# A change to a kernel

A Trainium2 kernel in raw Bass. Each change is traced through the code before it is run; then its result is given, and at the end why.

## The inputs

From the reference program:

~~~python
D_MODEL = 1024
BATCH = 1
SEQ = 512
DEPTH = 1
N_HEADS = 8
QK_NOPE_DIM = 64
QK_ROPE_DIM = 32
V_HEAD_DIM = 64
Q_LORA_RANK = 256
KV_LORA_RANK = 128
ATTN_WIDTH = N_HEADS * V_HEAD_DIM
CONV_WIDTH = 512
CONV_K = 3
N_BRANCH = 2
BRANCH_WIDTH = 512
D_FF = 2816
N_SUB = 3
ROPE_THETA = 10000.0
Q_BLOCK = 128
EPS = 1e-6
IN_COLS = Q_LORA_RANK + KV_LORA_RANK + QK_ROPE_DIM + 3 * CONV_WIDTH + N_BRANCH * D_MODEL
GRID_W = 64
CTX_LEN = 256
D_FOURIER = 256
FOURIER_GROUPS = 4
D_CONV = 256
CONV_WIDTH_2 = 31
N_NA_HEADS = 8
NA_HEAD_DIM = 64
D_NA = N_NA_HEADS * NA_HEAD_DIM
WIN_ROWS = 8
WIN_COLS = 16
QKV_START = D_FOURIER + 2 * D_CONV
KV_START = QKV_START + D_NA
D_IN = QKV_START + 3 * D_NA
D_MIX = D_FOURIER + D_CONV + D_NA
D_FF_2 = 4 * D_MODEL
N_MOD = 6
RMS_EPS = 1e-6
LN_EPS = 1e-5
_drawn_inputs = setup_inputs
def setup_inputs(seed=0):
    out = dict(first_inputs(seed))
    for name, value in second_inputs(seed + 1).items():
        if name != "x":
            out[name + "_2"] = value
    return out
def setup_inputs(seed=0):
    import zlib
    import numpy as np
    out = dict(_drawn_inputs(seed))
    spreads = {}
    factors = {'b_ada': 2.979,
     'q_a_norm': 8.0,
     'kv_a_norm': 8.0,
     'q_norm_nope': 8.0,
     'k_norm_nope': 8.0,
     'q_norm_rope': 8.0,
     'k_norm_rope': 8.0,
     'norm1_g_2': 4.511,
     'conv_dw_b_2': 30.781,
     'conv_norm_g_2': 20.909,
     'conv_norm_b_2': 49.707,
     'conv_pw_b_2': 44.007,
     'na_rpb_2': 8.0,
     'norm2_g_2': 3.664}
    for name, (base, spread) in spreads.items():
        noise = np.random.default_rng([zlib.crc32(name.encode()), seed]).standard_normal(out[name].shape)
        drawn = base * np.exp(spread * noise) if base else spread * noise
        out[name] = __import__('jax').numpy.asarray(drawn.astype(out[name].dtype))
    for name, factor in factors.items():
        out[name] = (out[name] * factor).astype(out[name].dtype)
    return out
~~~

## The kernel

This version passes the check below. Parts that the changes do not touch are left out, as marked.

~~~python
import numpy as np
import concourse.bass as bass
from concourse import mybir
from contextlib import ExitStack, contextmanager
F32 = mybir.dt.float32
F32R = mybir.dt.float32r
I32 = mybir.dt.int32
ALU = mybir.AluOpType
ACT = mybir.ActivationFunctionType
AX = mybir.AxisListType
P = 128
D = 1024
KC = D // P
S = 512
TT = S // P
CTX = 256
FF = 2816
EPS, LN_EPS = 1e-6, 1e-5
H = 8
DN, DR, DV = 64, 32, 64
# ... lines 21 to 23 left out
COLS, ROWS = 64, 8
WIN = 16
# ... lines 26 to 35 left out
DH = 64
# ... lines 37 to 40 left out
RING = 4
LEAD = 3
# ... lines 43 to 51 left out
U_GATE = U_CONV + 12
U_BRANCH = U_GATE + 16
# ... lines 54 to 57 left out
U_OUT2 = U_IN2 + 18
# ... lines 59 to 68 left out
        self.sem, self.n, self.it, self.per, self.start = sem, 0, None, 0, 0
    def enter(self, it, per):
        self.it, self.per, self.start = it, per, self.n
    def leave(self, times):
        assert self.n == self.start + self.per, (self.sem, self.n, self.start, self.per)
        self.n, self.it = self.start + self.per * times, None
# ... lines 75 to 78 left out
def loop(eng, times, *tallies):
    if times == 1:
        yield 0
        return
    with eng.Fori(0, times) as it:
        for t, per in tallies:
            t.enter(it, per)
        yield it
        for t, per in tallies:
            t.leave(times)
def block_pair_kernel(nc, a, out):
    with ExitStack() as ctx:
# ... lines 91 to 100 left out
        X = sb("X", [P, KC * S])
        H_HI = sb("H_HI", [P, KC * S], F32R)
        H_LO = sb("H_LO", [P, KC * S], F32R)
# ... lines 104 to 107 left out
        A_HI = sb("A_HI", [P, KC * S], F32R)
        A_LO = sb("A_LO", [P, KC * S], F32R)
# ... lines 110 to 124 left out
        SQ = sb("SQ", [P, 2 * S])
        UN = sb("UN", [P, 2 * S])
        NRM = sb("NRM", [P, 4 * S], over=where["SQ"])
        RINV = sb("RINV", [P, S])
# ... lines 129 to 139 left out
        GATES = sb("GATES", [P, 2 * KC * S], over=scratch)
# ... lines 141 to 143 left out
        QTOK = sb("QTOK", [P, TT * H * DQ], over=scratch + 2 * KC * S * 4)
        KTOK = sb("KTOK", [P, TT * H * DQ], over=where["QTOK"] + TT * H * DQ * 4)
        KRF = sb("KRF", [P, S], over=where["QTOK"])
        V = sb("V", [P, TT * H * DV], over=where["QTOK"])
# ... lines 148 to 203 left out
        PT2 = sb("PT2", [P, 4 * S], over=where["H_LO"] + 4 * S * 4)
        assert where["PT2"] + 4 * S * 4 <= where["H_LO"] + KC * S * 4
        PROB2 = sb("PROB2", [P, 4 * S], over=where["SQ"])
# ... lines 207 to 216 left out
        bank = [ctx.enter_context(nc.psum_tensor(f"bank{i}", [P, S], F32)) for i in range(8)]
# ... lines 218 to 222 left out
        strip_done = sem("strip_done")
        bank_free = sem("bank_free")
# ... lines 225 to 258 left out
        dve_seq = sem("dve_seq")
# ... lines 260 to 279 left out
        neg_ready = sem("neg_ready")
        exp_done = sem("exp_done")
# ... lines 282 to 286 left out
        olo_ready = sem("olo_ready")
# ... lines 288 to 320 left out
        ft_act = sem("ft_act")
# ... lines 322 to 335 left out
        def chunk(t, k, n=S):
            return t[:, bass.ds(k * n, n)]
        def heads(t):
            return t.rearrange("p (h d) -> p h d", h=H)
        def soft_pair(p, i):
            return STAT[:, 160 + p % 2 * 6 + 2 * i:160 + p % 2 * 6 + 2 * i + 2]
# ... lines 342 to 407 left out
        def _(sp):
            def load_strip(u, slot, src):
                dst = strip_of(RAW, slot)[:, 0:src.shape[1] * src.shape[2]]
                sp.wait_ge(lo_ready, u + 1)
                sp.dma_start(dst.rearrange("p (k n) -> p k n", k=src.shape[1]), src).then_inc(raw_in[slot], 16)
            def load_gem(slot, src):
                dst = GBUF[:, slot * KC * GEM:(slot + 1) * KC * GEM].rearrange("p (k n) -> p k n", k=KC)
                sp.dma_start(dst, src).then_inc(gem_in[slot], 16)
# ... lines 416 to 422 left out
            def load_ffn(u, f, seq, w13, w2, src):
                for part, (c0, chunks) in enumerate(FFN_PARTS):
                    ups, tile_up, downs, tile_down = GEM_PLAN[f][part]
                    per = up_turn(ups, chunks)
                    def turn(it):
# ... lines 428 to 492 left out
            for part in (0, 2, 1):
                u = U_CONV + 4 * (0, 2, 1)[part]
                for m in range(4):
                    if part == 0 and m == 3:
                        sp.wait_ge(strip_done, U_LATENT + RING + RING)
                    load_strip(u + m, m, w_in[:, :, i3 + part * CW + m * P:i3 + part * CW + (m + 1) * P])
                if part == 0:
                    sp.wait_ge(strip_done, U_LATENT + RING)
# ... lines 501 to 510 left out
            for s, col in enumerate(IN2_COLS):
                load_strip(U_IN2 + s, (U_IN2 + s) % RING, w_in2[:, :, col:col + P])
                if s == 8:
                    sp.wait_ge(strip_done, U_IN2 + 1 + RING)
# ... lines 515 to 577 left out
        def _(pe):
            def wait_strip(u):
                pe.wait_ge(lo_ready, u + (1 + RING))
                pe.wait_ge(bank_free, u + 1)
            def products(dst, slot, blocks, hi, lo, n, cols=P, first=True, last=True):
                for i, (b, k) in enumerate(blocks):
                    w_hi = W_HI[:, slot * STRIP + b * cols:slot * STRIP + (b + 1) * cols]
                    w_lo = W_LO[:, slot * STRIP + b * cols:slot * STRIP + (b + 1) * cols]
                    x_hi, x_lo = hi[:, k * n:(k + 1) * n], lo[:, k * n:(k + 1) * n]
                    pe.matmul(dst, w_hi, x_hi, start=first and i == 0, stop=False)
                    pe.matmul(dst, w_hi, x_lo, start=False, stop=False)
                    mm = pe.matmul(dst, w_lo, x_hi, start=False, stop=last and i == len(blocks) - 1)
                return mm
            def strip(u, slot, hi, lo, chunks=KC, n=S, cols=P, each=None):
                wait_strip(u)
                for k in range(chunks):
                    if each is not None:
                        pe.wait_ge(each[0], each[1] + k + 1)
                    mm = products(bank[slot][0:cols, 0:n], slot, [(k, k)], hi, lo, n, cols,
                                  first=k == 0, last=k == chunks - 1)
                mm.then_inc(strip_done, 1)
            def strips(u0, count, hi, lo, chunks=KC, n=S, each=None):
                with loop(pe, count // RING) as it:
                    for j in range(RING):
                        strip(it * RING + (u0 + j), (u0 + j) % RING, hi, lo, chunks, n, each=each if j == 0 else None)
            def narrow_strip(u, slot, hi, lo):
# ... lines 604 to 610 left out
                mm.then_inc(strip_done, 1)
            def first_strips(u0, hi, lo, each):
# ... lines 613 to 615 left out
                for k in range(KC):
# ... lines 617 to 622 left out
                    for s, cut in zip(slots, at):
                        mm = pe.matmul(bank[s][:, :], W_HI[:, cut], chunk(lo, k), start=False, stop=k == KC - 1)
                        if k == KC - 1:
                            mm.then_inc(strip_done, 1)
            def begin(u0, hi, lo, each):
# ... lines 628 to 647 left out
                for s in range(RING):
                    products(bank[s][:, :], s, [(KC - 1, KC - 1)], hi, lo, S, first=False).then_inc(strip_done, 1)
            def new_strips(u0, count, hi, lo, each):
                first_strips(u0, hi, lo, each)
                strip(u0 + LEAD, (u0 + LEAD) % RING, hi, lo)
                strips(u0 + RING, count - RING, hi, lo)
# ... lines 654 to 656 left out
            pe.sem_inc(strip_done, RING)
            def keep_warm(count, b=7):
                for _ in range(count):
                    pe.matmul(bank[b][:, 0:P], IDENT[:, :], ONES[:, :], start=True, stop=True)
            def stat(b=4, warm=4):
# ... lines 662 to 664 left out
                keep_warm(warm)
# ... lines 666 to 669 left out
            def spread(warm=4):
                keep_warm(warm)
# ... lines 672 to 676 left out
                keep_warm(2 * warm)
            def fold(c0, c1, tiles):
                pe.wait_ge(gem_done, tiles)
                for r in range(4):
                    mm = pe.matmul(bank[5][32 * r:32 * r + 32, c0:c1], SUM32[:, :],
                                   FOLDED[:, 4 * c0 + r:4 * c1:4], start=True, stop=True)
# ... lines 683 to 687 left out
            def ffn(u, after_up, after_down):
                for i, (_, chunks) in enumerate(FFN_PARTS):
                    if u == U_FFN0:
                        begin(u, H_HI, H_LO, normed())
                        strips(u + RING, 2 * chunks - RING, H_HI, H_LO)
                    elif i == 0:
                        new_strips(u, 2 * chunks, H_HI, H_LO, normed())
                    else:
                        strips(u, 2 * chunks, H_HI, H_LO)
                    u += 2 * chunks
                    after_up[i]()
# ... lines 699 to 705 stand in the diff
                    if p < pairs:
                        scores(p, lambda i: pe.wait_ge(exp_done, n0 + 2 * p - 3 + i) if p >= 2 else None)
                    meanwhile(p)
                    if 0 <= p - 2 < pairs:
                        m = p - 2
                        for i in range(2):
                            pe.wait_ge(prob_ready, n0 + 2 * m + i + 1)
                            if m >= 1:
                                pe.wait_ge(pt_ready, n0 + 2 * m - 1 + i)
                            for k in range(keys(m)):
# ... lines 716 to 721 stand in the diff
                        pe.wait_ge(pt_ready, n0 + 2 * m + 2)
                        if c >= 2 and j == 0:
                            pe.wait_ge(olo_ready, c0 + c - 1)
                        for k in range(keys(m)):
                            for i in range(2):
                                at = (m % 2 * 2 + i) * S + k * P
# ... lines 728 to 736 stand in the diff
                first_strips(U_LATENT, H_HI, H_LO, normed())
                narrow_strip(U_LATENT + 3, (U_LATENT + 3) % RING, H_HI, H_LO)
                strips(U_CONV, 4, H_HI, H_LO)
                pe.wait_ge(lat_sq, 3)
                pe.matmul(bank[4][:, :], ONES[:, :], SQ[:, 0:S], start=True, stop=False)
# ... lines 742 to 747 left out
                strips(U_CONV + 4, 8, H_HI, H_LO)
# ... lines 749 to 765 left out
                strips(U_GATE, 2 * KC, H_HI, H_LO)
# ... lines 767 to 776 left out
                pe.wait_ge(bank_free, U_BRANCH + RING)
                def scores(p, free):
# ... lines 779 to 784 left out
                def make_values(step):
                    if step != 1:
                        return
                    for n in range(2 * H, 2 * H + TT):
                        t = n - 2 * H
                        pe.wait_ge((turn_act, turn_dve)[n % 2], n // 2 - 1)
                        pe.matmul(bank[4 + n % 4][:, :], CKVT[:, t * P:(t + 1) * P],
# ... lines 792 to 806 stand in the diff
                pe.wait_ge(ctx_ready, 2)
                for i, b in enumerate((4, 6, 7, 5)):
                    if b == 5:
                        pe.wait_ge(ctx_mod, 1)
                    for k in (2 * i, 2 * i + 1):
                        for t in range(2):
                            mm = pe.transpose(bank[b][:, k % 2 * CTX + t * P:k % 2 * CTX + (t + 1) * P],
                                              CTOK[:, t * D + k * P:t * D + (k + 1) * P], IDENT[:, :])
                    mm.then_inc(ctx_turned, 1)
            def mixer2():
                pe.wait_ge(clo_ready, KC)
                strips(U_CTX, 4, C_HI, C_LO, n=CTX)
                stat(warm=0)
                strip(U_CTX + 4, U_CTX % RING, C_HI, C_LO, n=CTX)
                spread(warm=0)
                for j in range(1, 4):
                    strip(U_CTX + 4 + j, (U_CTX + j) % RING, C_HI, C_LO, n=CTX)
# ... lines 824 to 845 left out
                pe.wait_ge(bank_free, U_OUT2 + RING)
# ... lines 847 to 850 left out
                for t in range(2):
                    pe.wait_ge((vw_act, vw_dve)[t], 3)
                    for c in range(4):
                        mm = pe.transpose(bank[4 + t][:, c * P:(c + 1) * P], VTC[:, c * CTX + t * P:c * CTX + (t + 1) * P],
# ... lines 855 to 887 left out
                                       start=t + c == 0, stop=t + c == TT)
                mm.then_inc(ln_sum, 1)
                over_tokens(1)
                turn_biases(range(6, H))
                pe.wait_ge(ln_inv, 1)
                for t in range(TT):
                    mm = pe.matmul(bank[4][:, t * P:(t + 1) * P], LNR[:, TT + t:TT + t + 1].to_broadcast([P, P]), IDENT[:, :],
                                   start=True, stop=True)
                mm.then_inc(ln_sum, 1)
                pe.wait_ge(ft_act, 1)
                def make_outputs(step):
                    if step == 1:
                        pe.wait_ge(bias_ready, H)
                        pe.wait_ge(act_ready, 2)
                        for i, (w, x) in enumerate(((PW, ACC), (WF, FT))):
                            for m in range(2):
                                for c in range(2):
                                    mm = pe.matmul(bank[4 + 2 * i + m][:, :], w[:, (2 * c + m) * P:(2 * c + m + 1) * P], chunk(x, c),
                                                   start=c == 0, stop=c == 1)
                                mm.then_inc(mix_done, 1)
                        pe.wait_ge(mixed, 6)
                    if step == 3:
                        pe.wait_ge(mixed, 8)
                def scores(p, free):
                    c, j = p // TT, p % TT
                    free(1)
                    if p == 0:
                        pe.wait_ge(ft_dve, 1)
                    for part in range(2):
                        for i in range(2):
                            head = slice(DH * i, DH * i + DH)
                            if part:
                                key = KT2[head, c * KEYS + S:(c + 1) * KEYS]
                            else:
                                key = KT2[head, c * KEYS:c * KEYS + S].rearrange("p (r c) -> p r c", r=ROWS)[:, :, NEAR[j]:NEAR[j] + KW]
                            mm = pe.matmul(bank[p % 2 * 2 + i][:, part * CTX:(part + 1) * CTX],
                                           Q2[head, c * S + j * P:c * S + (j + 1) * P], key, start=True, stop=True)
                    mm.then_inc(score_done, 2)
                def values(h, j, k):
# ... lines 927 to 934 stand in the diff
                for part in range(MLP_PARTS):
                    u = U_MLP + 2 * KC * part
                    if part == 0:
                        new_strips(u, KC, H_HI, H_LO, normed())
                    else:
                        strips(u, KC, H_HI, H_LO)
                    if part < MLP_PARTS - 1:
                        strips(u + KC, KC, A_HI, A_LO, each=widened(KC))
                        continue
                    strips(u + KC, RING, A_HI, A_LO, each=widened(KC))
                    for j in range(RING, KC):
                        strip(u + KC + j, (u + j) % RING, A_HI, A_LO)
# ... lines 947 to 1013 left out
        def _(act):
            def split_hi(u, slot, turn):
                act.wait_ge(raw_in[slot], turn * 16 + 16)
                act.wait_ge(strip_done, u + 1)
                act.activation(strip_of(W_HI, slot), strip_of(RAW, slot), ACT.Copy).then_inc(hi_ready, 1)
# ... lines 1019 to 1022 left out
            silu, ahi, un = Tally(silu_ready), Tally(ahi_ready), Tally(un_ready)
            std, nhi, hsum = Tally(stat_ready), Tally(nhi_ready), Tally(head_sum)
            def square(k, j):
                act.activation(SQ[:, j * S:(j + 1) * S], chunk(X, k), ACT.Square).then_inc(sq_ready, 1)
# ... lines 1027 to 1029 left out
            def norm(shift, between=None):
                for k in range(KC):
                    act.wait_ge(un_ready, un.add())
# ... lines 1033 to 1036 left out
            def ffn_up(u0, chunks):
                def turn(it, u0, c0, split=0):
                    for p in range(2):
# ... lines 1040 to 1043 left out
                        act.wait_ge(strip_done, it * RING + (g + 1 + RING))
                        act.activation(SG[:, p * S:(p + 1) * S], bank[g % RING][:, :], ACT.Silu).then_inc(silu_ready, 1)
                        act.wait_ge(bank_free, it * RING + (g + 2 + RING))
                        act.activation(chunk(A_HI, it * 2 + (c0 + p)), HF[:, p * S:(p + 1) * S], ACT.Copy).then_inc(ahi_ready, 1)
                if u0 == U_FFN0:
                    turn(0, u0, 0, split=1)
                    with loop(act, chunks // 2 - 1) as it:
                        turn(it, u0 + RING, 2)
                else:
                    with loop(act, chunks // 2) as it:
                        turn(it, u0, 0)
            def down(u0, squares=None):
# ... lines 1056 to 1065 left out
                with loop(act, KC // RING) as it:
                    for j in range(RING):
                        split_next(u0, it, j)
            def attend(turn, keys, prob, pt, output, meanwhile):
                pairs = TT * H // 2
                p0, n0 = turn * pairs, turn * 2 * pairs
                for p in range(pairs + 4):
                    if 0 <= p - 2 < pairs:
                        m = p - 2
                        if m >= 2:
                            act.wait_ge(pv_done, p0 + m - 1)
                        for i in range(2):
                            act.wait_ge(prob_turned, n0 + 2 * m + i + 1)
                            act.activation(chunk(pt, m % 2 * 2 + i)[:, 0:keys(m)], bank[4 + i][:, 0:keys(m)], ACT.Copy).then_inc(pt_ready, 1)
                    if p < pairs:
                        for i in range(2):
                            act.wait_ge(neg_ready, n0 + 2 * p + i + 1)
                            act.activation(chunk(prob, p % 2 * 2 + i)[:, 0:keys(p)], bank[p % 2 * 2 + i][:, 0:keys(p)], ACT.Exp,
                                           bias=soft_pair(p, 0)[:, i:i + 1], accum_out=soft_pair(p, 1)[:, i:i + 1]).then_inc(exp_done, 1)
                    if p == 1:
                        meanwhile()
                    if p >= 7 and (p - 3) % TT == 0:
                        c = (p - 3) // TT - 1
                        act.wait_ge(pv_done, p0 + (c + 1) * TT)
                        output(c, bank[6 + c % 2][:, :]).then_inc(ohi_ready, 1)
            def mixer1():
                token_rms()
# ... lines 1093 to 1103 left out
                act.activation(RINV[:, :], bank[5][:, :], ACT.Sqrt, bias=CONST[:, 0:1], scale=1.0 / KR).then_inc(lat_std, 1)
                with loop(act, 2) as it:
# ... lines 1106 to 1121 left out
                with loop(act, TT, (hsum, 1)) as t:
# ... lines 1123 to 1125 left out
                    for j in range(RING):
                        split_next(U_GATE, t, j)
                        act.wait_ge(strip_done, t * RING + (U_GATE + j + 1 + RING))
                        act.activation(chunk(GATES, t * RING + j), bank[(U_GATE + j) % RING][:, :],
# ... lines 1130 to 1139 left out
                def values():
                    for n in range(2 * H, 2 * H + TT, 2):
                        act.wait_ge(turned, n + 1)
                        act.activation(chunk(V, n - 2 * H), bank[4 + n % 4][:, :], ACT.Copy).then_inc(turn_act, 1)
# ... lines 1144 to 1151 left out
            def mixer2():
                act.wait_ge(gem_done, T_2)
                def context_strip(s):
                    split_next(U_CTX, 0, s)
                    act.wait_ge(strip_done, U_CTX + s + 1 + RING)
                    dst = KT2[:, s * KEYS + S:(s + 1) * KEYS] if s < 4 else chunk(VTC, s - 4, CTX)
                    act.activation(dst, bank[(U_CTX + s) % RING][:, 0:CTX], ACT.Copy).then_inc(bank_free, 1)
# ... lines 1159 to 1166 left out
                for s in range(len(IN2_COLS)):
# ... lines 1168 to 1170 left out
                    if s in (2, 4):
                        act.wait_ge(strip_done, u + 1 + RING)
# ... lines 1173 to 1176 left out
                    if s >= 6:
                        act.wait_ge(strip_done, u + 1 + RING)
                        part, c = (s - 6) // 4, (s - 6) % 4
# ... lines 1180 to 1213 left out
                act.activation(by_token(chunk(FT, 0)), by_residue(bank[0][:, :]), ACT.Copy).then_inc(ft_act, 1)
# ... lines 1215 to 1230 left out
            def mlp():
                token_rms()
                norm(M_2 + 3 * KC)
                for part in range(MLP_PARTS):
                    u = U_MLP + 2 * KC * part
                    with loop(act, KC // RING) as it:
                        for j in range(RING):
                            split_next(u, it, j)
                            act.wait_ge(strip_done, it * RING + (u + j + 1 + RING))
# ... lines 1240 to 1252 left out
            def copy_x(n):
                act.wait_ge(x_turned, n + 1)
                act.activation(chunk(X, X_ORDER[n]), bank[X_ORDER[n]][:, :], ACT.Copy).then_inc(x_act, 1)
# ... lines 1256 to 1281 left out
            for k in range(KC):
                act.wait_ge(un_ready, un.add())
# ... lines 1284 to 1295 left out
            for i, (_, chunks) in enumerate(FFN_PARTS):
# ... lines 1297 to 1308 left out
                if i == 1:
                    for k in range(KC):
                        act.wait_ge(ctx_full, k + 1)
                        act.activation(chunk(C_HI, k, CTX), chunk(HF, k % 4, CTX), ACT.Copy).then_inc(chi_ready, 1)
# ... lines 1313 to 1321 left out
        def _(dve):
            seq = Tally(dve_seq)
            def after(ins):
                ins.then_inc(dve_seq, 1)
                dve.wait_ge(dve_seq, seq.add())
# ... lines 1327 to 1345 left out
            def gem_tile(slot, vec, at):
                g = GBUF[:, slot * KC * GEM:(slot + 1) * KC * GEM]
                acc = GACC[:, 0:GEM], GACC[:, GEM:]
                for k in range(KC):
                    if k < 2:
                        ins = dve.tensor_scalar(acc[k], g[:, k * GEM:(k + 1) * GEM], CSIL[:, vec + k:vec + k + 1], None, ALU.mult)
                    else:
                        dve.wait_ge(dve_seq, seq.add(0) - 1)
# ... lines 1354 to 1356 left out
                    ins.then_inc(dve_seq, 1)
                    seq.add()
                dve.wait_ge(dve_seq, seq.add(0))
# ... lines 1360 to 1363 left out
            def gem_step(slot, seq_no, vec, at, also=None):
                dve.wait_ge(gem_in[slot], gem_of[slot].add(16))
# ... lines 1366 to 1369 left out
                gem_tile(slot, vec, at).then_inc(gem_done, 1)
# ... lines 1371 to 1383 left out
            def norm(factor, shift, between=None):
                dve.wait_ge(rinv_ready, rinv.add())
                start = h_own.n
                def normed(k):
                    if k >= 4:
                        dve.wait_ge(h_ready, start + k - 3)
                    dve.scalar_tensor_tensor(out=chunk(NRM, k % 4), in0=chunk(X, k), scalar=AMOD[:, factor + k:factor + k + 1],
                                             in1=bank[4][:, :], op0=ALU.mult, op1=ALU.mult).then_inc(un_ready, 1)
# ... lines 1392 to 1402 left out
            def ffn_up(u0, chunks, ups, seq_no, vec, tile, also):
# ... lines 1404 to 1406 left out
                def turn(it, skip=False):
                    for c in range(per):
# ... lines 1409 to 1413 left out
                        dve.wait_ge(strip_done, it * 2 * per + (g + 2 + RING))
                        dve.tensor_tensor(HF[:, p * S:(p + 1) * S], SG[:, p * S:(p + 1) * S], bank[(g + 1) % RING][:, :],
                                          ALU.mult).then_inc(bank_free, 2)
# ... lines 1417 to 1419 left out
                        dve.tensor_tensor(chunk(A_LO, it * per + c), HF[:, p * S:(p + 1) * S],
                                          chunk(A_HI, it * per + c).bitcast(F32), ALU.subtract).then_inc(alo_ready, 1)
                        if ups and c < GEM_RING:
                            gem_step(c, it * GEM_RING + (seq_no + c), vec, tile(it, c), also if c % 2 else None)
                if u0 == U_FFN0:
                    turn(0, skip=True)
                    for it in range(1, chunks // per):
                        turn(it)
                else:
                    with loop(dve, chunks // per, (silu, per), (ahi, per), (alo_own, per), *gem) as it:
                        turn(it)
            def down(u0, gate, gate0, seq_no=0, vec=None, tile=None, gem_at=()):
                def turn(it, strips):
                    for j in strips:
                        split_next(u0, it, j)
                        dve.wait_ge(strip_done, it * RING + (u0 + j + 1 + RING))
                        dve.scalar_tensor_tensor(out=chunk(X, it * RING + j), in0=bank[(u0 + j) % RING][:, :],
                                                 scalar=gate[:, bass.ds(it * RING + (gate0 + j), 1)],
                                                 in1=chunk(X, it * RING + j), op0=ALU.mult, op1=ALU.add).then_inc(bank_free, 1)
                        if u0 + KC == STRIPS:
                            dve.wait_ge(bank_free, u0 + j + 1 + RING)
                            dve.tensor_scalar(chunk(YT, j), chunk(X, j), COL1[:, V_FIN + j:V_FIN + j + 1], None,
                                              ALU.mult).then_inc(y_ready, 1)
# ... lines 1443 to 1445 left out
                if gem_at or u0 + KC == STRIPS:
                    turn(0, range(KC))
                else:
                    with loop(dve, KC // RING) as it:
                        turn(it, range(RING))
            def ffn(u, f, seq_no, vec, gate0, also, after_up, after_down):
                for part, (_, chunks) in enumerate(FFN_PARTS):
                    ups, tile_up, downs, tile_down = GEM_PLAN[f][part]
                    ffn_up(u, chunks, ups, seq_no, vec, tile_up, also)
                    after_up[part]()
                    u, seq_no = u + 2 * chunks, seq_no + ups
                    down(u, GHALF, gate0, seq_no, vec, tile_down, GEM_AFTER if downs else ())
                    after_down[part]()
                    u, seq_no = u + KC, seq_no + downs
            def attend(turn, keys, masked, prob, output, meanwhile):
                pairs = TT * H // 2
                p0, n0, c0 = turn * pairs, turn * 2 * pairs, turn * H // 2
                def maximum(p, i):
                    dve.tensor_reduce(soft_pair(p, 0)[:, i:i + 1], bank[p % 2 * 2 + i][:, 0:keys(p)], AX.X, ALU.max,
                                      negate=True).then_inc(neg_ready, 1)
                def normalized(m, i):
                    probs = chunk(prob, m % 2 * 2 + i)[:, 0:keys(m)]
                    dve.tensor_scalar(probs, probs, soft_pair(m, 2)[:, i:i + 1], None, ALU.mult).then_inc(prob_ready, 1)
                for p in range(pairs + 4):
                    if turn == 0:
                        for i in range(2):
                            if p < pairs:
                                dve.wait_ge(score_done, n0 + 2 * p + i + 1)
                                after(masked(p, i, bank[p % 2 * 2 + i]))
                                maximum(p, i)
                            if 0 <= p - 1 < pairs:
                                dve.wait_ge(exp_done, n0 + 2 * (p - 1) + i + 1)
                                after(dve.reciprocal(soft_pair(p - 1, 2)[:, i:i + 1], soft_pair(p - 1, 1)[:, i:i + 1]))
                                normalized(p - 1, i)
                    else:
                        if p < pairs:
                            dve.wait_ge(score_done, n0 + 2 * p + 2)
                            for i in range(2):
                                masked(p, i, bank[p % 2 * 2 + i]).then_inc(dve_seq, 1)
                                seq.add()
                            for i in range(2):
                                dve.wait_ge(dve_seq, seq.add(0) - 1 + i)
                                maximum(p, i)
                        if 0 <= p - 1 < pairs:
                            dve.wait_ge(exp_done, n0 + 2 * (p - 1) + 2)
                            after(dve.reciprocal(soft_pair(p - 1, 2), soft_pair(p - 1, 1)))
                            for i in range(2):
                                normalized(p - 1, i)
                    if p == 1:
                        meanwhile()
                    if p >= 7 and (p - 3) % TT == 0:
                        c = (p - 3) // TT - 1
                        dve.wait_ge(ohi_ready, c0 + c + 1)
                        output(c, bank[6 + c % 2][:, :]).then_inc(olo_ready, 1)
            def mixer1():
                token_factors()
                norm(A_1 + KC, 24)
                for j in range(4):
                    split_next(U_LATENT, 0, j)
                    dve.wait_ge(strip_done, U_LATENT + j + 1 + RING)
# ... lines 1506 to 1511 left out
                for j in range(4):
                    split_next(U_CONV, 0, j)
                    dve.wait_ge(strip_done, U_CONV + j + 1 + RING)
# ... lines 1515 to 1517 left out
                after(dve.reciprocal(RINV[:, :], RINV[:, :]))
                for k in range(2):
                    after(dve.scalar_tensor_tensor(out=chunk(CQT, k), in0=chunk(CQT, k), scalar=COL1[:, V_QA + k:V_QA + k + 1],
                                                   in1=UN[:, S:2 * S], op0=ALU.mult, op1=ALU.mult))
                after(dve.scalar_tensor_tensor(out=CKVT[:, :], in0=CKVT[:, :], scalar=COL1[:, V_KVA:V_KVA + 1],
                                               in1=RINV[:, :], op0=ALU.mult, op1=ALU.mult))
# ... lines 1524 to 1526 left out
                for j in range(4):
                    split_next(U_CONV + 4, 0, j)
                    dve.wait_ge(strip_done, U_CONV + 4 + j + 1 + RING)
                    ins = dve.tensor_tensor(ub[j][:, CK - 1:], bank[(U_CONV + j) % RING][:, :], chunk(XV, j), ALU.mult)
# ... lines 1531 to 1533 left out
                    after(dve.tensor_scalar(chunk(XV, j), ub[j][:, 0:S], taps[0], None, ALU.mult))
                    for t in range(1, CK):
                        after(dve.scalar_tensor_tensor(out=chunk(XV, j), in0=ub[j][:, t:t + S], scalar=taps[t],
                                                       in1=chunk(XV, j), op0=ALU.mult, op1=ALU.add))
# ... lines 1538 to 1555 left out
                for j in range(4):
                    split_next(U_CONV + 8, 0, j)
                    dve.wait_ge(strip_done, U_CONV + 8 + j + 1 + RING)
                    dve.tensor_tensor(chunk(XV, j), bank[(U_CONV + j) % RING][:, :], chunk(XV, j), ALU.mult).then_inc(bank_free, 1)
# ... lines 1560 to 1573 left out
                def scaled(x, inv, w):
                    after(dve.tensor_tensor(x, x, over_features(inv, x.shape[2]), ALU.mult))
                    after(dve.tensor_tensor(x, x, over_heads(w, x.shape[1]), ALU.mult))
                def rotated(x, t, tmp):
# ... lines 1578 to 1581 left out
                    dve.tensor_tensor(m[0], x1, cos, ALU.mult)
                    dve.tensor_tensor(m[1], x2, sin, ALU.mult)
                    dve.tensor_tensor(m[2], x2, cos, ALU.mult)
                    after(dve.tensor_tensor(m[3], x1, sin, ALU.mult))
                    dve.tensor_tensor(x1, m[0], m[1], ALU.subtract)
                    after(dve.tensor_tensor(x2, m[2], m[3], ALU.add))
                with loop(dve, TT, (seq, 14), (hsq, 3), (hstd, 2)) as t:
# ... lines 1589 to 1592 left out
                    dve.tensor_reduce(STAT[:, 0:H], heads(TQ0[:, :])[:, :, 0:DN], AX.X, ALU.add)
                    dve.tensor_reduce(STAT[:, H:2 * H], TQ1[:, 0:H * DN].rearrange("p (h d) -> p h d", h=H), AX.X, ALU.add)
                    dve.tensor_reduce(STAT[:, 2 * H:3 * H], heads(TQ0[:, :])[:, :, DN:], AX.X, ALU.add)
                    dve.tensor_reduce(STAT[:, 3 * H:3 * H + 1], TQ1[:, H * DN:H * DN + DR], AX.X, ALU.add).then_inc(head_sum, 1)
# ... lines 1597 to 1601 left out
                    rotated(q[:, :, DN:], t, RINV[:, :])
# ... lines 1603 to 1612 left out
                def values():
                    for n in range(2 * H + 1, 2 * H + TT, 2):
                        dve.wait_ge(turned, n + 1)
                        dve.tensor_copy(chunk(V, n - 2 * H), bank[4 + n % 4][:, :]).then_inc(turn_dve, 1)
                def masked(p, i, scores):
                    own = scores[:, p % TT * P:(p % TT + 1) * P]
                    return dve.tensor_tensor(own, own, CAUSAL[:, :], ALU.add)
                attend(0, lambda p: (p % TT + 1) * P, masked, PROB,
                       lambda c, src: dve.tensor_tensor(chunk(A_LO, c), src, chunk(A_HI, c).bitcast(F32), ALU.subtract), values)
                with loop(dve, KC // RING, (seq, 2 * RING)) as it:
                    for j in range(RING):
# ... lines 1624 to 1631 stand in the diff
                        dve.tensor_tensor(chunk(H_LO, it * RING + j), un, chunk(H_HI, it * RING + j).bitcast(F32),
                                          ALU.subtract).then_inc(mlo_ready, 1)
                down(U_OUT, MOD, 40)
            def mixer2():
                for s in range(4):
                    split_next(U_CTX, 0, s)
# ... lines 1638 to 1646 left out
                def convolve(count):
                    for c, t in taps[:count]:
                        tap, v = COL3[:, 2 * t + c:2 * t + c + 1], cv[c][:, t:t + S]
                        if t == 0:
                            ins = dve.tensor_scalar(chunk(ACC, c), v, tap, COL1[:, V_DWB + c:V_DWB + c + 1], ALU.mult, ALU.add)
                        else:
                            ins = dve.scalar_tensor_tensor(out=chunk(ACC, c), in0=v, scalar=tap, in1=chunk(ACC, c),
                                                           op0=ALU.mult, op1=ALU.add)
# ... lines 1655 to 1661 left out
                for s in range(len(IN2_COLS)):
                    u = U_IN2 + s
                    split_next(U_IN2, 0, s)
                    if s < 2:
                        dve.wait_ge(strip_done, u + 1 + RING)
# ... lines 1667 to 1676 left out
                    elif s in (3, 5):
                        c = s // 2 - 1
                        dve.wait_ge(strip_done, u + 1 + RING)
                        dve.wait_ge(sig_ready, c + 1)
                        ins = dve.tensor_tensor(cv[c][:, PAD2:PAD2 + S], bank[u % RING][:, :], SQ[:, c * S:(c + 1) * S], ALU.mult)
# ... lines 1682 to 1687 left out
                def biases(heads):
                    for h in heads:
                        dve.wait_ge(rpb_turned, h + 1)
                        span = bank[BIAS_BANKS[h]][:, 0:SPAN]
                        for v in range(3):
                            first = WIN - v * WIN // 2
# ... lines 1694 to 1706 left out
                for c in range(2):
                    dve.scalar_tensor_tensor(out=chunk(ACC, c), in0=bank[4][:, :], scalar=-1.0 / CW2, in1=chunk(ACC, c),
                                             op0=ALU.mult, op1=ALU.add).then_inc(dev_ready, 1)
# ... lines 1710 to 1716 left out
                for c in range(2):
                    dve.tensor_tensor(chunk(ACC, c), chunk(ACC, c), bank[4][:, :], ALU.mult).then_inc(z_ready, 1)
# ... lines 1719 to 1736 left out
            def mlp():
                token_factors()
                norm(A_2 + KC, M_2 + 3 * KC)
                for part in range(MLP_PARTS):
                    u = U_MLP + 2 * KC * part
                    with loop(dve, KC // RING, (silu, RING), (ahi, RING), (alo_own, RING)) as it:
                        for j in range(RING):
# ... lines 1744 to 1748 left out
                            dve.tensor_tensor(hf, SG[:, j % 2 * S:(j % 2 + 1) * S], bank[(u + j) % RING][:, :],
                                              ALU.mult).then_inc(bank_free, 1)
# ... lines 1751 to 1770 left out
            def context_rms():
                dve.wait_ge(ctx_std, 1)
                after(dve.reciprocal(STAT[:, 204:206], STAT[:, 200:202]))
                for j in range(2):
                    dve.tensor_scalar(CTOK[:, j * D:(j + 1) * D], CTOK[:, j * D:(j + 1) * D], STAT[:, 204 + j:205 + j], None,
                                      ALU.mult).then_inc(ctx_ready, 1)
            def context():
# ... lines 1778 to 1780 left out
                for k in range(KC + 1):
                    if k < KC:
# ... lines 1783 to 1785 left out
                        dve.tensor_scalar(chunk(HF, k % 4, CTX), bank[(4, 6, 7, 5)[k // 2]][:, k % 2 * CTX:(k % 2 + 1) * CTX],
                                          AMOD[:, A_CTX + k:A_CTX + k + 1], MOD[:, M_CTX + k:M_CTX + k + 1],
                                          ALU.mult, ALU.add).then_inc(ctx_full, 1)
                    if k >= 1:
                        dve.wait_ge(chi_ready, k)
                        dve.tensor_tensor(chunk(C_LO, k - 1, CTX), chunk(HF, (k - 1) % 4, CTX),
                                          chunk(C_HI, k - 1, CTX).bitcast(F32), ALU.subtract).then_inc(clo_ready, 1)
# ... lines 1793 to 1795 left out
            def copy_x(n):
                dve.wait_ge(x_turned, n + 1)
                dve.tensor_copy(chunk(X, X_ORDER[n]), bank[X_ORDER[n]][:, :]).then_inc(x_dve, 1)
# ... lines 1799 to 1815 left out
            for k in range(KC):
# ... lines 1817 to 1824 left out
                dve.scalar_tensor_tensor(out=chunk(NRM, k % 4), in0=chunk(X, k), scalar=AMOD[:, A_1 + k:A_1 + k + 1],
                                         in1=bank[4][:, :], op0=ALU.mult, op1=ALU.mult).then_inc(un_ready, 1)
# ... lines 1827 to 1843 left out
            for t in range(TT):
                dve.wait_ge(y_turned, TT + t + 1)
                dve.tensor_scalar(YTOK[:, t * D + S:(t + 1) * D], bank[t][:, :], RMS[:, TT + t:TT + t + 1],
                                  None, ALU.mult).then_inc(ytok_dve, 1)
# ... lines 1848 to 1852 left out
def constants():
    f = 1.0 / np.float32(10000) ** (np.arange(0, DR, 2, dtype=np.float32) / np.float32(DR))
    feat = np.arange(DH)
    turn = 2 * np.pi * np.outer(feat, feat) / DH
    two = np.kron(np.eye(2), np.cos(turn)), np.kron(np.eye(2), np.sin(turn))
    tok = np.arange(S)
    turn = 2 * np.pi * (np.outer(tok, tok) % S) / S
# ... lines 1860 to 1862 left out
    for v, (tile, w) in enumerate(((0, 0), (1, 8), (3, 32))):
        col, key = QC * tile + np.arange(P)[:, None] % QC, w + np.arange(KW)[None, :]
        first = np.clip(col - WIN // 2, 0, COLS - WIN)
# ... lines 1866 to 1886 left out
~~~

## The check

Each version is built for the chip and then run in the instruction-level simulator with its race detector on. The run must end, and the outputs must be finite and agree with the reference within bounds. A version can fail by a data race, a semaphore race, a deadlock, NaN or inf, wrong values, a read of memory that it has not written, or a refusal by the build. The simulator fills memory that was never written with NaN and refuses most reads of bytes that still belong to an earlier tile. The race detector takes semaphore waits and drains, with what follows from them, as order. Queue order serves between TensorE's matmuls and transposes, except in the row-tile case below; on another engine it does not order a compute instruction's write after an earlier compute instruction's read, whatever the distance. It also counts as data races, when nothing orders them, two engines on one PSUM bank and 32-partition quadrant, reads included; two matmuls from different row tiles of one tiling mode into one bank and quadrant; and two Pool instructions in which different Q7 cores both read or both write the same 16 partitions, the cores being counted from each operand's start partition. A wait on an engine's compute instruction covers its earlier compute instructions. Most reads of SBUF or PSUM bytes last written under another tensor's name are refused, padding included.

## Change 1, to the kernel above

~~~diff
--- before.py
+++ after.py
@@ -699,7 +699,7 @@
                     strips(u, KC, A_HI, A_LO, chunks, each=widened(chunks))
                     u += KC
                     after_down[i]()
-            def attend(turn, scores, keys, prob, pt, values, meanwhile):
+            def attend(turn, scores, keys, prob, pt, values, meanwhile, ahead):
                 pairs = TT * H // 2
                 p0, n0, c0 = turn * pairs, turn * 2 * pairs, turn * H // 2
                 for p in range(pairs + 3):
@@ -716,6 +716,11 @@
                                 at = (m % 2 * 2 + i) * S + k * P
                                 mm = pe.transpose(bank[4 + i][:, k * P:(k + 1) * P], prob[:, at:at + P], IDENT[:, :])
                             mm.then_inc(prob_turned, 1)
+                            if p == pairs and i == 0:
+                                pe.wait_ge(exp_done, n0 + 2 * pairs - 2)
+                                ahead(0, 0, 1)
+                            if p == pairs + 1 and i == 0:
+                                ahead(0, 3, 4)
                     if p >= 3:
                         m = p - 3
                         c, j = m // TT, m % TT
@@ -728,9 +733,13 @@
                                 mm = pe.matmul(bank[6 + c % 2][DH * i:DH * i + DH, j * P:(j + 1) * P], values(2 * c + i, j, k),
                                                pt[:, at:at + P], start=k == 0, stop=k == keys(m) - 1)
                         mm.then_inc(pv_done, 1)
+                    if p == pairs:
+                        ahead(0, 1, 3)
+                    if p == pairs + 1:
+                        ahead(1, 0, 2)
+                ahead(1, 2, 4)
                 pe.wait_ge(exp_done, n0 + 2 * pairs)
-                keep_warm(8, 0)
-                pe.wait_ge(olo_ready, c0 + H // 2)
+                ahead(2, 0, 4)
             def mixer1():
                 stat()
                 spread()
@@ -792,15 +801,23 @@
                                   UKV[:, :].rearrange("p (h d) -> p h d", h=H)[:, :, DN:], start=True, stop=True).then_inc(turned, 1)
                     pe.wait_ge(turn_act, H + TT // 2)
                     pe.wait_ge(turn_dve, H + TT // 2)
+                def convolved(j, first, last):
+                    slot = (U_BRANCH + j) % RING
+                    if first == 0:
+                        wait_strip(U_BRANCH + j)
+                    products(bank[slot][:, :], slot, [(4 + k, 4 + k) for k in range(first, last)], A_HI, A_LO, S,
+                             first=first == 0, last=last == 4)
                 attend(0, scores, lambda p: p % TT + 1, PROB, PT,
-                       lambda h, j, k: V[:, (k * H + h) * DV:(k * H + h + 1) * DV], make_values)
-                with loop(pe, KC // RING) as it:
-                    for j in range(RING):
-                        u = it * RING + (U_BRANCH + j)
-                        slot = (U_BRANCH + j) % RING
-                        wait_strip(u)
-                        products(bank[slot][:, :], slot, [(k, k) for k in range(4)], A_HI, A_LO, S)
-                        products(bank[4 + slot][:, :], slot, [(k, k) for k in range(4, KC)], A_HI, A_LO, S).then_inc(strip_done, 1)
+                       lambda h, j, k: V[:, (k * H + h) * DV:(k * H + h + 1) * DV], make_values, convolved)
+                for j in range(KC):
+                    slot = (U_BRANCH + j) % RING
+                    if j >= LEAD:
+                        convolved(j, 0, 4)
+                    for k in range(4):
+                        if j == 0:
+                            pe.wait_ge(olo_ready, k + 1)
+                        mm = products(bank[4 + slot][:, :], slot, [(k, k)], A_HI, A_LO, S, first=k == 0, last=k == 3)
+                    mm.then_inc(strip_done, 1)
                 new_strips(U_OUT, KC, H_HI, H_LO, (mhi_ready, 0, mlo_ready, 0))
             def context():
                 fold(M_CTX, M_COLS, T_2)
@@ -927,8 +944,21 @@
                     if k < 2:
                         return VW[:, ((2 * j + k) * H + h) * DH:((2 * j + k) * H + h + 1) * DH]
                     return VC[:, ((k - 2) * H + h) * DH:((k - 2) * H + h + 1) * DH]
-                attend(1, scores, lambda p: 4, PROB2, PT2, values, make_outputs)
-                strips(U_OUT2, KC, A_HI, A_LO)
+                def gathered(j, first, last):
+                    slot = (U_OUT2 + j) % RING
+                    if first == 0:
+                        wait_strip(U_OUT2 + j)
+                    products(bank[slot][:, :], slot, [(k, k) for k in range(first, last)], A_HI, A_LO, S, first=first == 0, last=False)
+                attend(1, scores, lambda p: 4, PROB2, PT2, values, make_outputs, gathered)
+                for j in range(KC):
+                    slot = (U_OUT2 + j) % RING
+                    if j >= LEAD:
+                        gathered(j, 0, 4)
+                    for k in range(4, KC):
+                        if j == 0:
+                            pe.wait_ge(olo_ready, H // 2 + k - 3)
+                        mm = products(bank[slot][:, :], slot, [(k, k)], A_HI, A_LO, S, first=False, last=k == KC - 1)
+                    mm.then_inc(strip_done, 1)
             def mlp():
                 stat()
                 spread()
@@ -1624,8 +1654,8 @@
                         b, un = (U_BRANCH + j) % RING, UN[:, j % 2 * S:(j % 2 + 1) * S]
                         split_next(U_BRANCH, it, j)
                         dve.wait_ge(strip_done, it * RING + (U_BRANCH + j + 1 + RING))
-                        after(dve.tensor_tensor(un, bank[b][:, :], chunk(GATES, it * RING + j), ALU.mult))
-                        after(dve.tensor_tensor(RINV[:, :], bank[4 + b][:, :], chunk(GATES, it * RING + (KC + j)), ALU.mult))
+                        after(dve.tensor_tensor(un, bank[4 + b][:, :], chunk(GATES, it * RING + j), ALU.mult))
+                        after(dve.tensor_tensor(RINV[:, :], bank[b][:, :], chunk(GATES, it * RING + (KC + j)), ALU.mult))
                         dve.sem_inc(bank_free, 1)
                         dve.tensor_tensor(un, un, RINV[:, :], ALU.add).then_inc(merged, 1)
                         dve.wait_ge(mhi_ready, it * RING + (j + 1))
~~~

### Trace

1. Hunks in the diff's order.
   - `attend` gains the argument `ahead`.
   - Inside the transposes, `ahead(0, 0, 1)` runs at p == pairs after `exp_done`, and `ahead(0, 3, 4)` at p == pairs + 1.
   - After the value matmuls come `ahead(0, 1, 3)`, `ahead(1, 0, 2)` and `ahead(1, 2, 4)`. Once `exp_done` is complete, `ahead(2, 0, 4)` replaces `keep_warm` and the `olo_ready` wait.
   - mixer1 gets `convolved`, writing `bank[slot]` from A chunks 4..7. The tail puts chunks 0..3 in `bank[4 + slot]`, with `olo_ready` waits.
   - mixer2 gets `gathered`, writing `bank[slot]` from A chunks 0..3 with slot `(U_OUT2 + j) % RING`. The tail adds chunks 4..7.
   - DVE swaps `bank[b]` and `bank[4 + b]` in the merge.

2. Schedule. pairs = TT * H // 2 = 16, and p runs 0..18. Pair p's scores go to banks `p % 2 * 2 + i`, so pair 14 uses banks 0 and 1, and pair 15 uses banks 2 and 3. Transposes use banks 4 and 5, values banks 6 and 7. Strip j of the early work uses bank slot = (base + j) % 4.

3. What is U_BRANCH mod 4? SP calls `load_strip(u + m, m, ...)` with u = U_CONV + 4·x, while PE's `strips(U_CONV, ...)` takes slot `(u0 + j) % RING`. The two agree only if U_CONV is a multiple of 4. `U_GATE = U_CONV + 12` and `U_BRANCH = U_GATE + 16` keep that, so slots for j = 0, 1, 2 are banks 0, 1, 2.

4. Turn 0, bank 0. At p = 16 PE waits `exp_done` >= 0 + 32 - 2 = 30. Each Exp increments by one, in order, so 30 covers pairs 0..14. ACT's read of banks 0 and 1 for pair 14 is then finished, and DVE's mask and maximum precede the Exp through `neg_ready`. `ahead(0, ...)` in bank 0 and `ahead(1, ...)` in bank 1 are ordered. `ahead(2, 0, 4)` in bank 2 stands behind `exp_done` >= 32. Turn 0's score banks close here.

5. Turn 0, chain flags. `convolved(0, 0, 1)` starts with first true; (1, 3) and (3, 4) continue. Is the order 0, 1–2, 3? At p = 16 the transposes call (0, 0, 1), then after the values (0, 1, 3); at p = 17 comes (0, 3, 4), whose last is true. Nothing else starts a group in bank 0 in between. Strip 1 runs (0, 2) at p = 17 and (2, 4) after the loop. The chains are complete.

6. Turn 0, the tail. Strip 0 puts chunk k in bank 4 after `olo_ready` >= k + 1. Bank 4's last transpose was copied by ACT, covered by the `pt_ready` wait `n0 + 2 * m + 2` at p = 18. Banks 6 and 7 are read by the outputs, and `olo_ready` >= 4 in strip 0 precedes strips 2 and 3. `strip_done` gets one increment per strip, in order. The merge in DVE takes chunks 0..3 from `bank[4 + b]` with gate j and chunks 4..7 from `bank[b]` with gate KC + j, the same pairing as before. Whether the convolution's own halves in A chunks 4..7 are waited for before `convolved` depends on left-out lines; nothing is rested on that.

7. Turn 1, which banks? The offset of U_OUT2 mod 4 decides. After U_BRANCH come 8 branch strips and 8 output strips (`new_strips(U_OUT, KC, ...)`). The second FFN has parts of 2·chunks plus KC; `strips` runs `count // RING` rounds, so each count is a multiple of 4. The context has 8 strips (U_CTX to U_CTX + 7). Strip numbers must run contiguously, because `strip_done` rises by one per strip and every reader waits for u + 1 + RING, itself or through another engine. The defining lines 54 to 57 are left out, but these counts put U_IN2 at 0 mod 4. The printed line `U_OUT2 = U_IN2 + 18` then gives U_OUT2 = 2 mod 4.

8. So `gathered(0, ...)` writes bank 2, `gathered(1, ...)` bank 3, and `gathered(2, ...)` bank 0. In turn 1 the banks 2 and 3 belong to pair 15, the last scores. Is pair 15 finished at p = 16? n0 = 32, so the wait is `exp_done` >= 32 + 30 = 62, which means pairs 0..14 of this turn. Pair 15's two Exps bring it to 63 and 64 and are not covered.

9. Does another wait cover ACT's Exp of pair 15, i = 0, in bank 2? Before the call PE waited for `prob_ready` >= 32 + 28 + 1 = 61. DVE's iteration p = 15 issues `masked(15)`, `maximum(15, ...)`, then the reciprocal and `normalized(14, 0)`. So the DVE accesses to bank 2 are done, and `neg_ready` has been raised, but Exp 15 has only become eligible. PE's `pt_ready` wait, `n0 + 2 * m - 1 + i` = 59, is met by the ACT copy of pair 13, which ACT issues at its p = 15 before its Exps of pair 15. `wait_strip(U_OUT2)` asks `lo_ready` and `bank_free`; the latter was already met by `pe.wait_ge(bank_free, U_OUT2 + RING)` before the attention. `lo_ready` marks a weight split; the seen lines do not tie it to this Exp, since bank reuse is the only reason the splits would wait and these slots' previous strips are done.

10. The access pair is therefore: ACT `activation(chunk(prob, 2)..., bank[2][:, 0:512], ACT.Exp, ...)` reading, against PE `matmul(bank[2], w_hi, x_hi, start=True)` writing the same 512 columns and all quadrants. Nothing orders them. The Trainium skill's PSUM page says that a TensorE write and a ScalarE read on one bank and quadrant at the same time is a collision with wrong data. If PE wins outright, pair 15's softmax is also computed on projection sums.

11. The next call, `ahead(0, 1, 3)` after the values of m = 13 at p = 16, sits in the same window. At p = 17, `ahead(0, 3, 4)` and `ahead(1, 0, 2)` follow `prob_ready` for pair 15: (3, 4) after its i = 0, and `gathered(1, ...)` in bank 3 after both. In turn 1, `normalized(15, ...)` waits `exp_done` for both Exps, so bank 3 is ordered.

12. Remaining operands in turn 1. A chunks 0..3 come from the convolution and Fourier outputs; `make_outputs` waits `mixed` >= 8 at step 3, well before p = 16. The tail's `olo_ready` waits are 4 + k - 3 = 5..8, matching c0 = 4. Its last strips add with start false, after `gathered(j, 0, 4)` for j >= 3. No deadlock appears: `exp_done` 62 does not depend on PE's later work.

13. Weighing. The turn 0 use is consistent because its base is 0 mod 4. The turn 1 use lands two banks further on, where the `exp_done` bound is one pair too low, so an unordered write over bank 2 meets the pending Exp. That is a conflict by missing order on every schedule, before any wrong number can be compared. The remaining doubt is the hidden numbering of U_IN2. The forecast is a data race in the second attention.

Verdict before the run: it fails with a data race (chance of passing: 10 in 100).

### Result

The version failed with a data race.

~~~text
PsumBankConflict: PSUM bank conflict (core 0): PE WRITE(bank2) and the earlier Activation READ(bank2) both use PSUM bank 2, partitions 0-31, and nothing orders them: the earlier instruction is Activation instruction #656 and engine PE is only synchronized with Activation instructions through #654.
Prior Instruction I-9622 : ACT Activation wait:S[neg_ready]>=63 out=[dt.float32@PROB2_136_set+1024:[[2048, 128], [1, 512]], dt.float32@STAT_70_set+168:[[256, 128], [1, 1]]] in=[dt.float32@bank2_set:[[512, 128], [1, 512]], dt.float32@STAT_70_set+166:[[256, 128], [1, 1]], 1, 0] func=ActivationFunctionType.Exp  update:S[exp_done]++1
Current Instruction I-6387 :  PE Matmult wait:S[bank_free]>=211 out=[dt.float32@bank2_set:[[512, 128], [1, 512]]] in=[dt.float32r@A_HI_55_set:[[4096, 128], [1, 512]], dt.float32r@W_HI_58_set+2048:[[4096, 128], [1, 128]]] start_tensor_calc=True stop_tensor_calc=False tile_size=(128, 128) tile_position=(0, 0) 
~~~

## Trying a fix

Steps 8 to 10 found it: bank_free >= 211 makes U_OUT2 210, so `gathered(0, 0, 1)` writes bank2, while the Exp after neg_ready >= 63 is the 63rd and PE waits for 62. Turn 1 must wait for 63; turn 0's bank 0 needs only 30.

~~~diff
--- before.py
+++ after.py
@@ -718,5 +718,5 @@
                             mm.then_inc(prob_turned, 1)
                             if p == pairs and i == 0:
-                                pe.wait_ge(exp_done, n0 + 2 * pairs - 2)
+                                pe.wait_ge(exp_done, n0 + 2 * pairs - 2 + turn)
                                 ahead(0, 0, 1)
                             if p == pairs + 1 and i == 0:
~~~

In turn 1 the wait becomes 63, which covers the Exp reading bank 2. That Exp needs only scores and maxima issued at p == 15, so no cycle arises. Bank 3 is written after `prob_ready` 64, which follows `exp_done` 64; bank 0 follows the final wait. The conflict should be gone. Left are the hidden order of `mixed` against A chunks 0 to 3 and the left-out count of strips split before the attention. Chance of passing: 88 in 100.

The patched version passed the check.

The run confirms a wait for 63 in turn 1 and found no further fault; the patched version was not run on a chip. The patch cures the fault and gives up the overlap of strip 0 with pair 15's first Exp. "needs only 30" is false: bank 0's last Exp is the 29th. "needs only scores and maxima issued at p == 15" omits the copies of pair 13, which ACT issues first.

## Why change 1 failed

The rule, from the check and the Trainium skill's PSUM page, is that two engines may not use one PSUM bank and quadrant unordered.

Before the change, `exp_done` at n0 + 2 * pairs and `olo_ready` at c0 + H // 2 preceded every output strip, so the last Exp had finished.

The results of a run on a chip could be harmed: the skill page reports an error status and wrong read data for such overlaps.

The trace in hindsight. Steps 7 to 9 decided it, and their counts 62, 61 and 59 hold, as do turn 0's 30 and 32. One side reason in step 9 does not: the printed `split_hi` waits for `raw_in` and for `strip_done` at u + 1, which is the weight load and the reuse of the weight slot, not the reuse of a bank. That `lo_ready` does not order this Exp still holds, as the failing run shows. Step 13 calls the `exp_done` bound one pair too low; for bank 2 it is one Exp too low, 62 where 63 is needed, as the patch shows. Step 7 rested on left-out lines for U_IN2; the failing run bears out its result. Step 6 left open the waits before `convolved` on the convolution's halves. The patched version leaves those calls as they were and passes, so the check found no fault there. The `ahead(0, 1, 3)` call of step 11 writes the same bank behind the raised wait, so it is covered too.

To carry over. When one early-start helper serves two loops, work out for each loop which banks its early calls write, and check that a wait, or what follows from one, orders each write after every other engine's last use of that bank.
